# A change to a kernel

A Trainium2 kernel in raw Bass. Each change is traced through the code before it is run; then its result is given, and at the end why.

## The inputs

From the reference program:

~~~python
D_MODEL = 1024
BATCH = 1
SEQ = 1024
DEPTH = 1
DEC_BATCH = 1
DEC_SEQ = 1024
PAST_LEN = 128
N_META = 16
GRID_W = 64
Q_BLOCK = 128
ROPE_BASE = 10000.0
NORM_EPS = 1e-6
GQA_HEADS = D_MODEL // 128
GQA_KV_HEADS = GQA_HEADS // 4
GQA_HEAD_DIM = 64
MLA_HEADS = D_MODEL // 128
MLA_NOPE_DIM = 64
MLA_ROPE_DIM = 32
MLA_V_DIM = 64
MLA_Q_RANK = 3 * D_MODEL // 8
MLA_KV_RANK = D_MODEL // 4
N_EXPERTS = 16
CAPACITY_FACTOR = 2
EXPERT_FF = D_MODEL // 2
IN_SPLIT_SIZES = (
    GQA_HEADS * GQA_HEAD_DIM,
    GQA_KV_HEADS * GQA_HEAD_DIM,
    GQA_KV_HEADS * GQA_HEAD_DIM,
    MLA_Q_RANK,
    MLA_KV_RANK,
    MLA_ROPE_DIM,
    2 * D_MODEL,
)
IN_COLS = int(sum(IN_SPLIT_SIZES))
IN_SPLIT_IDX = tuple(int(i) for i in np.cumsum(IN_SPLIT_SIZES)[:-1])
kernel_name = 'hybrid_gqa_mla_ec_encoder'
_drawn_inputs = setup_inputs
def setup_inputs(seed: int = 0) -> dict:
    key = jax.random.key(seed)
    ks = jax.random.split(key, 24)
    f32 = jnp.float32
    def nrm(k, shape, scale):
        return jax.random.normal(k, shape, f32) * scale
    def gain(k, shape):
        return 1.0 + 0.05 * jax.random.normal(k, shape, f32)
    Dp = DEPTH
    return {
        'x_prompt': nrm(ks[0], (BATCH, SEQ, D_MODEL), 1.0),
        'x_sample': nrm(ks[1], (DEC_BATCH, DEC_SEQ, D_MODEL), 1.0),
        'meta_tokens': nrm(ks[2], (N_META, D_MODEL), 1.0),
        'attn_norm': gain(ks[3], (Dp, D_MODEL)),
        'w_in': nrm(ks[4], (Dp, D_MODEL, IN_COLS), D_MODEL ** -0.5),
        'gqa_q_norm': gain(ks[5], (Dp, GQA_HEAD_DIM)),
        'gqa_k_norm': gain(ks[6], (Dp, GQA_HEAD_DIM)),
        'mla_q_norm': gain(ks[7], (Dp, MLA_Q_RANK)),
        'mla_kv_norm': gain(ks[8], (Dp, MLA_KV_RANK)),
        'mla_w_uq': nrm(ks[9], (Dp, MLA_Q_RANK, MLA_HEADS * (MLA_NOPE_DIM + MLA_ROPE_DIM)), MLA_Q_RANK ** -0.5),
        'mla_w_ukv': nrm(ks[10], (Dp, MLA_KV_RANK, MLA_HEADS * (MLA_NOPE_DIM + MLA_V_DIM)), MLA_KV_RANK ** -0.5),
        'w_o_gqa': nrm(ks[11], (Dp, GQA_HEADS * GQA_HEAD_DIM, D_MODEL), (GQA_HEADS * GQA_HEAD_DIM) ** -0.5),
        'w_o_mla': nrm(ks[12], (Dp, MLA_HEADS * MLA_V_DIM, D_MODEL), (MLA_HEADS * MLA_V_DIM) ** -0.5),
        'w_out': nrm(ks[13], (Dp, D_MODEL, D_MODEL), D_MODEL ** -0.5),
        'ffn_norm': gain(ks[14], (Dp, D_MODEL)),
        'w_router': nrm(ks[15], (Dp, D_MODEL, N_EXPERTS), D_MODEL ** -0.5),
        'w_gate': nrm(ks[16], (Dp, N_EXPERTS, D_MODEL, EXPERT_FF), D_MODEL ** -0.5),
        'w_up': nrm(ks[17], (Dp, N_EXPERTS, D_MODEL, EXPERT_FF), D_MODEL ** -0.5),
        'w_down': nrm(ks[18], (Dp, N_EXPERTS, EXPERT_FF, D_MODEL), EXPERT_FF ** -0.5),
        'final_norm': gain(ks[19], (D_MODEL,)),
    }
def setup_inputs(seed=0):
    import zlib
    import numpy as np
    out = dict(_drawn_inputs(seed))
    spreads = {}
    factors = {'meta_tokens': 5.247,
     'attn_norm': 6.429,
     'gqa_q_norm': 8.0,
     'gqa_k_norm': 8.0,
     'mla_q_norm': 8.0,
     'mla_kv_norm': 6.921,
     'ffn_norm': 8.0}
    for name, (base, spread) in spreads.items():
        noise = np.random.default_rng([zlib.crc32(name.encode()), seed]).standard_normal(out[name].shape)
        drawn = base * np.exp(spread * noise) if base else spread * noise
        out[name] = __import__('jax').numpy.asarray(drawn.astype(out[name].dtype))
    for name, factor in factors.items():
        out[name] = (out[name] * factor).astype(out[name].dtype)
    return out
~~~

## The kernel

This version passes the check below. Parts that the changes do not touch are left out, as marked.

~~~python
import math
from contextlib import ExitStack
import concourse.bass as bass
from concourse import mybir
F32 = mybir.dt.float32
F32R = mybir.dt.float32r
I32 = mybir.dt.int32
U32 = mybir.dt.uint32
ALU = mybir.AluOpType
ACT = mybir.ActivationFunctionType
AX_X = mybir.AxisListType.X
P = 128
D = 1024
DK = D // P
GROUPS = 2
SEQ = 1024
META = 16
TOK = SEQ + META
XCH = SEQ // P
# ... lines 20 to 22 left out
HEADS = 8
# ... lines 24 to 28 left out
VD = 64
# ... lines 30 to 37 left out
CAP = 2 * TOK // E
# ... lines 39 to 46 left out
EARLY = 2 * (DK + 2 * (HEADS * HD // P)) * (TOK // 2)
QUADS = HEADS // KV
G_Q = QUADS * TOK
# ... lines 50 to 56 left out
        self.eng, self.sem, self.per_step, self.s, self.n = eng, sem, per_step, s, 0
# ... lines 58 to 80 left out
def scratch_tensors(nc):
    def t(name, shape):
        return nc.dram_tensor(name, shape, F32).ap()
    return dict(
        hn_t=t("hn_t", [2, GROUPS, P, DK, TOK]),
        lat_x=t("lat_x", [GROUPS, XCH, P, QRK + KVRK, P]),
        lat_meta=t("lat_meta", [GROUPS, P, QRK + KVRK, META]),
        kr_t=t("kr_t", [2, GROUPS, ROT, TOK]),
        gq_t=t("gq_t", [GROUPS, HEADS, P, TOK]),
        gk_t=t("gk_t", [2, GROUPS, KV, P, TOK]),
        gv=t("gv", [GROUPS, TOK, KV, 2 * HD]),
# ... lines 92 to 95 left out
        mv=t("mv", [GROUPS, TOK, HEADS, 2 * VD]),
        o_t=t("o_t", [2, 2, GROUPS, HEADS * HD, TOK]),
        mix_t=t("mix_t", [2, GROUPS, P, DK, TOK]),
        h_rows=t("h_rows", [GROUPS * TOK, D]),
        t_rows=t("t_rows", [GROUPS * TOK, D]),
        aff_t=t("aff_t", [GROUPS * E, TOK]),
# ... lines 102 to 109 left out
class Units:
    def __init__(self, nc, ctx, q0):
        self.spare = Region(nc, ctx, "spare", G_Q)
        self.q = [q0.at(0, "t_q0", [P, G_Q], F32R), self.spare.at(0, "t_q1", [P, G_Q], F32R)]
        self.k = ctx.enter_context(nc.sbuf_tensor("t_k", [P, 2, 2, TOK], F32R))
# ... lines 115 to 117 left out
    def load_qk(self, sp, scr, u):
# ... lines 119 to 121 left out
        if mla:
            half = slice(h % 2 * NOPE, h % 2 * NOPE + NOPE)
            turned = slice(h % 4 * ROT, h % 4 * ROT + ROT)
            for part in range(2):
                for which, tile in enumerate((q[0:QK_M, part * TOK:(part + 1) * TOK], k[0:QK_M, p, part, :])):
                    sp.dma_start(tile[0:NOPE, 0:SEQ].bitcast(F32).rearrange("p (i n) -> p i n", n=2 * P),
                                 scr["mqk_x"][part, g, :, half, which, h // 2, :].rearrange("i p n -> p i n")).then_inc(loaded, 16)
                    sp.dma_start(tile[0:NOPE, SEQ:TOK].bitcast(F32), scr["mqk_meta"][part, half, which, h // 2, :])\
                        .then_inc(loaded, 16)
                qr = q[NOPE:QK_M, part * TOK:(part + 1) * TOK]
                sp.dma_start(qr[:, 0:SEQ].bitcast(F32).rearrange("p (i n) -> p i n", n=2 * P),
                             scr["mrot_x"][part, g, :, turned, h // 4, :].rearrange("i p n -> p i n")).then_inc(loaded, 16)
                sp.dma_start(qr[:, SEQ:TOK].bitcast(F32), scr["mrot_meta"][part, turned, h // 4, :]).then_inc(loaded, 16)
                sp.dma_start(k[NOPE:QK_M, p, part, :].bitcast(F32), scr["kr_t"][part, g, :, :]).then_inc(loaded, 16)
        else:
# ... lines 137 to 139 left out
            sp.dma_start(q[:, 0:QUADS * SEQ].rearrange("p (h n) -> p h n", h=QUADS).bitcast(F32),
                         scr["gq_t"][g, heads, :, 0:SEQ].rearrange("h p n -> p h n")).then_inc(loaded, 16)
            sp.dma_start(q[:, QUADS * SEQ:G_Q].rearrange("p (h n) -> p h n", h=QUADS).bitcast(F32),
                         scr["gq_t"][g, heads, :, SEQ:TOK].rearrange("h p n -> p h n")).then_inc(loaded, 16)
    def load_v(self, sp, scr, u):
        mla, g, h = UNITS[u]
        p = u % 2
        values = scr["mv"] if mla else scr["gv"]
        sp.dma_start(self.v[:, p, 0:XCH, :].bitcast(F32),
                     values[g, 0:SEQ, h, :].rearrange("(i p) n -> p i n", p=P)).then_inc(self.v_loaded[p], 16)
        for at in (0, M_AT):
            sp.dma_start(self.v[at:at + META, p, XCH, :].bitcast(F32), values[g, SEQ:TOK, h, :]).then_inc(self.v_loaded[p], 16)
class LatentLoads:
    def __init__(self, nc, early):
# ... lines 154 to 157 left out
        self.loaded = [nc.alloc_semaphore("l_loaded0"), nc.alloc_semaphore("l_loaded1")]
# ... lines 159 to 166 left out
class MixLoads:
    WIDE = TOK // 2
    NB = 2
    W = WIDE // NB
    OK = HEADS * HD // P
    HALF_K = DK + OK
    GATES = TOKEN_COLS
    def __init__(self, nc, early, q0):
        self.first = early.at(0, "c_tokens0", [P, 2, DK + 2 * self.OK, self.WIDE], F32R)
# ... lines 176 to 182 left out
    def load_tokens(self, sp, scr, tile, t, b, k):
        g, h = t // 2, t % 2
        cols = slice(h * self.WIDE + b * self.W, h * self.WIDE + (b + 1) * self.W)
        for part in range(2):
# ... lines 187 to 200 left out
class ResidualLoads:
    def __init__(self, nc, late):
        self.mt0 = late.at(0, "r_mt0", [P, 2, DK, P], F32R)
        self.loaded = [nc.alloc_semaphore("r_loaded0"), nc.alloc_semaphore("r_loaded1")]
    def load_mixed(self, sp, scr, g):
        for part in range(2):
            sp.dma_start(self.mt0[:, part, :, :].bitcast(F32), scr["mix_t"][part, g, :, :, 0:P]).then_inc(self.loaded[0], 16)
def load_slab(sp, io, raw, e, j, loaded):
    one = bass.ds(e, 1)
    if j < FK:
        dst = raw[:, j % RAW, :].rearrange("p (a k n) -> p a k n", a=2, k=DK)
        for a, name in enumerate(("w_gate", "w_up")):
# ... lines 213 to 222 left out
def at_least(eng, semaphore, value):
    if not isinstance(value, int) or value > 0:
        eng.wait_ge(semaphore, value)
def wait_alone(eng, semaphore, value, passed):
    if not isinstance(value, int) or value > 0:
        eng.wait_ge(semaphore, value)
        eng.sem_inc(passed, 1)
def tile_index(s, g):
    return s // 2 if isinstance(s, int) else (s - g) // 2
def place(s, g):
    if isinstance(s, int) and s == STEPS - 1:
        return range(GROUPS), slice(SEQ, TOK)
# ... lines 235 to 239 left out
def steps(eng, body, before, after, left=0):
# ... lines 241 to 248 left out
class Fills:
    def __init__(self, kinds, before, after):
        order = [(kind, j + off) for j in range(-before, STEPS + after) for kind, off in kinds
                 if 0 <= j + off < STEPS]
        self.number = {key: n for n, key in enumerate(order)}
# ... lines 254 to 264 left out
def split_product(pe, out_of, k_tiles, hi_of, lo_of, w_hi, w_lo, spans, k_ready=None, between=None):
    for k in range(k_tiles):
        if k_ready:
            k_ready(k)
        for n, (left, right) in enumerate(((hi_of(k), w_hi), (hi_of(k), w_lo), (lo_of(k), w_hi))):
            for c, (lo, hi) in enumerate(spans):
# ... lines 271 to 275 left out
def project(nc, io, scr, block, ident, early, ahead):
    N = STEPS
    STAGED = 4
    with ExitStack() as ctx:
        def sb(name, shape, dt=F32):
            return ctx.enter_context(nc.sbuf_tensor("a_" + name, shape, dt))
        def sem(name):
            return nc.alloc_semaphore("a_" + name)
# ... lines 284 to 311 left out
        gain_loaded, const_loaded, sp_passed = sem("gain_loaded"), sem("const_loaded"), sem("sp_passed")
# ... lines 313 to 319 left out
        v_hi, v_split, pool_passed = sem("v_hi"), sem("v_split"), sem("pool_passed")
# ... lines 321 to 323 left out
        STORES = 16 * 7
# ... lines 325 to 332 left out
        def store_projected(eng, s, gg, g, cols, r):
            eng.dma_start(scr["gq_t"][gg, :, :, cols].rearrange("h p n -> p h n"),
                          q_st[:, :, 0:r].bitcast(F32)).then_inc(qkv_stored, 16)
            for part, tile in enumerate((kc_hi, kc_lo)):
# ... lines 337 to 342 left out
        def _(sp):
            def load_x(s, g):
                wait_alone(sp, hn_ready, s - 1, sp_passed)
# ... lines 346 to 358 left out
            sp.dma_start(table[:, :, :], io["rope"][0:SEQ, :].rearrange("(i p) c -> p i c", p=P)).then_inc(const_loaded, 16)
            sp.dma_start(q_gain[:, :], spread(io["mla_q_norm"][0, :], 0, P)).then_inc(const_loaded, 16)
            sp.dma_start(kv_gain[:, :], spread(io["mla_kv_norm"][0, :], 0, P)).then_inc(const_loaded, 16)
            for row, name in enumerate(("gqa_q_norm", "gqa_k_norm")):
                sp.dma_start(gain_rows[:, row, :], spread(io[name][0, :], 0, P)).then_inc(const_loaded, 16)
            sp.dma_start(meta_table[:, :], io["rope"][SEQ:TOK, :]).then_inc(const_loaded, 16)
            def body(j, parity):
# ... lines 366 to 368 left out
                if isinstance(j, int) and j == N - 3:
                    sp.wait_ge(piece_lo, DK)
                    ahead.load_weights(sp, io)
                    sp.wait_ge(qkv_stored, STORES * 3)
                    ahead.load_first(sp, scr)
                s, g = j + 1, 1 - parity
                if valid(s):
                    groups, cols = place(s, g)
                    r = rows_of(s)
                    wait_alone(sp, tp_lo, fill("hnT", s, g)[0] + 1, sp_passed)
                    for gg in groups:
                        for part, tile in enumerate((hn_hi, hn_lo)):
# ... lines 381 to 383 left out
                if valid(s):
                    groups, cols = place(s, g)
                    r = rows_of(s)
                    wait_alone(sp, tp_lo, fill("kcT", s, g)[0] + 1, sp_passed)
                    wait_alone(sp, v_split, s + 1, sp_passed)
                    wait_alone(sp, post_done, s + 1, sp_passed)
                    store_projected(sp, s, groups[0], g, cols, r)
            steps(sp, body, 1, 1, left=1)
            def finish(sp):
                body(N, N % 2)
                sp.wait_ge(qkv_stored, STORES * (N + 1))
# ... lines 395 to 398 left out
        def _(pe):
            def turn(kind, s, g, tiles):
# ... lines 401 to 404 left out
                for k, tile in enumerate(tiles):
# ... lines 406 to 443 left out
        def _(act):
# ... lines 445 to 457 left out
            def body(j, parity, halves=(0, 1)):
# ... lines 459 to 496 left out
                if valid(s) and 1 in halves:
                    at_least(act, qkv_stored, STORES * s)
                    copy_hi("qT", s, g, lambda r: q_st[:, :, 0:r], HEADS)
                    copy_hi("kcT", s, g, lambda r: kc_hi[:, :, 0:r], KV + 1)
                    if isinstance(s, int) and s == N - 1:
# ... lines 502 to 504 left out
                        store_projected(act, s, 1, g, slice(SEQ, TOK), META)
# ... lines 506 to 617 left out
        def _(pool):
            identity_matrix(pool, ident, ident_ready)
            def body(j, parity):
                s, g = j - 1, 1 - parity
                if valid(s):
# ... lines 623 to 625 left out
                    at_least(pool, qkv_stored, STORES * s)
                    v = proj[0:r, g, V0:CQ0].rearrange("p (h d) -> p h d", d=HD)
                    pool.sem_inc(pool_passed, 1)
# ... lines 629 to 633 left out
    return dict(rest=rest, multiplied=(proj_filled, N), evacuated=[(proj_act, N), (proj_dve, N)], head_sums=(post_chain, (N - 1) * POST_LINKS + 1),
                used_table=(post_done, N - 1), turned=(tp_lo, fill("kcT", N - 1, 0)[0] + 1),
                stored=lambda steps_done: (qkv_stored, STORES * steps_done),
                inputs_stored=[(hn_stored[0], 32 * ((N + 1) // 2 + 1)), (hn_stored[1], 32 * (N // 2))])
def latents(nc, io, scr, block, ident, early, ahead, projected, first_units, pads_ready):
    N = GROUPS * DOUBLES + 1
    PAIRS = HEADS // 2
    WIDE = 2 * P
    LATS = QRK + KVRK
    with ExitStack() as ctx:
        def sb(name, shape, dt=F32):
            return ctx.enter_context(nc.sbuf_tensor("l_" + name, shape, dt))
        def sem(name):
            return nc.alloc_semaphore("l_" + name)
# ... lines 648 to 652 left out
        m_words, v_words = 2 * PAIRS * WIDE, 2 * HEADS * 2 * VD
# ... lines 654 to 658 left out
        lat_hi[0], lat_lo[0] = sb("lat_hi0", [P, LATS, WIDE], F32R), sb("lat_lo0", [P, LATS, WIDE], F32R)
        raw[1] = sb("lat1", [P, 2, LATS, P])
        lat_hi[1], lat_lo[1] = sb("lat_hi1", [P, LATS, WIDE], F32R), sb("lat_lo1", [P, LATS, WIDE], F32R)
        m_hi = [early.at(hn_at, "l_m_hi0", [P, 2, PAIRS, WIDE], F32R), sb("m_hi1", [P, 2, PAIRS, WIDE], F32R)]
        m_lo = [early.at(hn_at + m_words, "l_m_lo0", [P, 2, PAIRS, WIDE], F32R), sb("m_lo1", [P, 2, PAIRS, WIDE], F32R)]
        vm = [early.at(hn_at + 2 * m_words, "l_vm0", [P, 2, HEADS, 2 * VD], F32R),
              early.at(proj_at, "l_vm1", [P, 2, HEADS, 2 * VD], F32R)]
        r_hi = [early.at(heads_at, "l_r_hi0", [P, 2, WIDE], F32R), early.at(heads_at + 2 * WIDE, "l_r_hi1", [P, 2, WIDE], F32R)]
# ... lines 667 to 672 left out
        r_lo = [spare.at(at + p * 2 * WIDE, f"l_r_lo{p}", [P, 2, WIDE], F32R) for p in range(2)]
        acc = ctx.enter_context(nc.psum_tensor("l_acc", [P, 8, 512], F32))
        Q, TURN, R, K, V = slice(0, 2), 2, 3, slice(4, 6), slice(6, 8)
        turn_acc = acc[:, TURN, :].rearrange("p (q n) -> p q n", q=2)
        table_loaded, table_scaled = sem("table_loaded"), sem("table_scaled")
        sp_passed, pool_passed = sem("sp_passed"), sem("pool_passed")
        piece_hi, piece_lo = sem("piece_hi"), sem("piece_lo")
        loaded, lat_split_hi, lat_split_lo = ahead.loaded, sem("lat_split_hi"), sem("lat_split_lo")
        r_filled, q_filled, k_filled, t_filled, v_filled = (
            sem("r_filled"), sem("q_filled"), sem("k_filled"), sem("t_filled"), sem("v_filled"))
        q_hi, k_hi, t_hi, v_hi = sem("q_hi"), sem("k_hi"), sem("t_hi"), sem("v_hi")
# ... lines 684 to 690 stand in the diff
            return [(0, META)] if s == N - 1 else [(0, P), (1, P)]
        def place_of(s):
            return s % 2, s // 2
        def splits_until(s):
            return sum(len(tiles(t)) for t in range(s + 1))
        def blocks(bank, n):
            return acc[:, bank, :].rearrange("p b (c n) -> p (b c) n", n=WIDE)[:, :, 0:n]
        weights = [(wr_hi, wr_lo, raw_uq, QK_M, NOPE, QK_M), (wq_hi, wq_lo, raw_uq, QK_M, 0, NOPE),
                   (wk_hi, wk_lo, raw_ukv, NOPE + VD, 0, NOPE), (wv_hi, wv_lo, raw_ukv, NOPE + VD, NOPE, NOPE + VD)]
# ... lines 700 to 708 left out
        def _(sp):
            def load(s):
                g, i = place_of(s)
                if s >= 2:
                    wait_alone(sp, lat_split_lo, splits_until(s - 2), sp_passed)
# ... lines 714 to 716 left out
                for t in range(2):
                    sp.dma_start(raw[s % 2][:, t, :, :], scr["lat_x"][g, 2 * i + t, :, :, :]).then_inc(loaded[s % 2], 16)
            def turned_home(name, s, part):
                if s == N - 1:
                    return scr[name + "_meta"][part]
                g, i = place_of(s)
                return scr[name + "_x"][part, g, i]
            def store_m(s, which, ready):
                wait_alone(sp, ready, s + 1, sp_passed)
# ... lines 726 to 746 stand in the diff
                .then_inc(table_loaded, 16)
            sp.dma_start(meta_table[:, :], io["rope"][SEQ:TOK, 2 * HD:]).then_inc(table_loaded, 16)
            wait_alone(sp, *projected["stored"](4), sp_passed)
            load(1)
            wait_alone(sp, *projected["stored"](STEPS - 1), sp_passed)
            load(2)
            projected["rest"]["sync"](sp)
            first_units.load_qk(sp, scr, 0)
            for s in range(N):
                store_m(s, 0, q_lo)
# ... lines 757 to 764 stand in the diff
        @block.tensor
        def _(pe):
            for evacuated, value in projected["evacuated"]:
                pe.wait_ge(evacuated, value)
            def by_rows(s, k0, k_tiles, w_hi, w_lo, cols, out_of):
                for t, r in tiles(s):
                    at = t * P
                    ins = split_product(pe, lambda c, w: out_of(t, r), k_tiles,
                                        lambda k: lat_hi[s % 2][:, k0 + k, at:at + r],
                                        lambda k: lat_lo[s % 2][:, k0 + k, at:at + r], w_hi, w_lo, [(0, cols)])
                return ins
            def by_columns(s, k0, k_tiles, w_hi, w_lo, out):
                n = width(s)
                for h in range(PAIRS):
                    for k in range(k_tiles):
                        whi, wlo = w_hi[:, k, h * P:(h + 1) * P], w_lo[:, k, h * P:(h + 1) * P]
                        xhi, xlo = lat_hi[s % 2][:, k0 + k, 0:n], lat_lo[s % 2][:, k0 + k, 0:n]
                        for m, (w, x) in enumerate(((whi, xhi), (whi, xlo), (wlo, xhi))):
# ... lines 783 to 788 left out
            for s in range(N):
                n = width(s)
# ... lines 791 to 793 left out
                by_rows(s, 0, QRK, wr_hi, wr_lo, HEADS * ROT, lambda t, r: acc[0:r, R, t * WIDE:(t + 1) * WIDE])\
# ... lines 795 to 805 left out
                at_least(pe, t_lo, s)
# ... lines 807 to 812 left out
                at_least(pe, v_lo, s)
                by_rows(s, QRK, KVRK, wv_hi, wv_lo, HEADS * VD, lambda t, r: acc[0:r, 6 + t, :]).then_inc(v_filled, 1)
        @block.scalar
        def _(act):
            head_squares, last_halves = projected["rest"]["scalar"]
            def split_latent(s):
                for n, (t, r) in enumerate(tiles(s)):
# ... lines 820 to 830 left out
            for s in range(N):
                n, p = width(s), s % 2
# ... lines 833 to 835 left out
                if s == 0:
                    act.wait_ge(*projected["head_sums"])
                    for landed, value in projected["inputs_stored"]:
                        act.wait_ge(landed, value)
                if s == 1:
                    act.wait_ge(*projected["stored"](STEPS + 1))
                at_least(act, stored[p], STORES * (s // 2))
                act.activation(m_hi[p][:, 0, :, 0:n], blocks(Q, n), ACT.Copy, scale=QK_M ** -0.5).then_inc(q_hi, 1)
                if s == 0:
                    last_halves()
                    split_latent(1)
# ... lines 847 to 852 stand in the diff
                r, c = (META, 1) if s == N - 1 else (P, 2)
                act.copy(vm[p][0:r, 0:c, :, 0:VD], acc[0:r, 6:6 + c, :].rearrange("p t (h d) -> p t h d", d=VD)).then_inc(v_hi, 1)
        @block.vector
        def _(dve):
            head_roots, last_heads, last_halves = projected["rest"]["vector"]
            def split_latent(s):
                before = splits_until(s - 1)
                for n, (t, r) in enumerate(tiles(s)):
                    dve.wait_ge(lat_split_hi, before + n + 1)
                    dve.tensor_tensor(lat_lo[s % 2][:, :, t * P:t * P + r], raw[s % 2][:, t, :, 0:r],
                                      lat_hi[s % 2][:, :, t * P:t * P + r].bitcast(F32), ALU.subtract).then_inc(lat_split_lo, 1)
            def split_weights(of):
                for n, (w, k) in enumerate(PIECES):
# ... lines 866 to 870 left out
            def rotate(s):
                dve.wait_ge(r_filled, s + 1)
                g, i = place_of(s)
                for t, r in tiles(s):
                    tab = meta_table[:, :] if s == N - 1 else table[:, 2 * i + t, :]
                    cos, sin = tab[0:r, 0:ROT], tab[0:r, ROT:2 * ROT]
                    row = acc[0:r, R, t * WIDE:(t + 1) * WIDE].rearrange("p (h c) -> p h c", h=HEADS)
# ... lines 878 to 894 left out
            for s in range(N):
                n, p = width(s), s % 2
# ... lines 897 to 905 left out
                dve.wait_ge(k_hi, s + 1)
                dve.tensor_tensor(m_lo[p][:, 1, :, 0:n], blocks(K, n), m_hi[p][:, 1, :, 0:n].bitcast(F32), ALU.subtract)\
                    .then_inc(k_lo, 1)
                dve.wait_ge(t_hi, s + 1)
                dve.tensor_tensor(r_lo[p][:, :, 0:n], turn_acc[:, :, 0:n], r_hi[p][:, :, 0:n].bitcast(F32), ALU.subtract)\
                    .then_inc(t_lo, 1)
                dve.wait_ge(v_hi, s + 1)
                r, c = (META, 1) if s == N - 1 else (P, 2)
                dve.tensor_tensor(vm[p][0:r, 0:c, :, VD:], acc[0:r, 6:6 + c, :].rearrange("p t (h d) -> p t h d", d=VD),
                                  vm[p][0:r, 0:c, :, 0:VD].bitcast(F32), ALU.subtract).then_inc(v_lo, 1)
# ... lines 916 to 927 stand in the diff
    MIXERS = 2
    CH = XCH + 1
    PER = 3
    RING = 3
    WIDE = PER * P
    PAIR = M_AT + META
    units = UNITS
    chunks = []
    for u, (mla, g, h) in enumerate(units):
# ... lines 937 to 940 left out
    N = len(chunks)
# ... lines 942 to 951 left out
    def width(b):
        return sum(rows(n) for n in range(b * PER, (b + 1) * PER))
# ... lines 954 to 957 left out
    order = [("meta_scores", 0)]
# ... lines 959 to 968 left out
    number = {kind: f for f, kind in enumerate(order)}
# ... lines 970 to 974 left out
    with ExitStack() as ctx:
        def sb(name, shape, dt=F32):
            return ctx.enter_context(nc.sbuf_tensor("t_" + name, shape, dt))
        def sem(name):
            return nc.alloc_semaphore("t_" + name)
        q, k, v = held.q, held.k, held.v
        pt_meta = sb("pt_meta", [P, 2, WIDE], F32R)
# ... lines 982 to 987 left out
        low_half, scales, summed = sb("low_half", [VD, 2, WIDE]), sb("scales", [VD, 2, WIDE]), sb("summed", [VD, 2, WIDE])
        out_hi, out_lo = sb("out_hi", [VD, 2, WIDE], F32R), sb("out_lo", [VD, 2, WIDE], F32R)
        probs = sb("probs", [P, 2, SEQ])
        pt_hi, pt_lo = sb("pt_hi", [P, 2, XCH, WIDE], F32R), sb("pt_lo", [P, 2, XCH, WIDE], F32R)
        s_ps = ctx.enter_context(nc.psum_tensor("t_s_ps", [P, 2, SEQ], F32))
# ... lines 993 to 995 left out
        stored = [sem("stored0"), sem("stored1")]
# ... lines 997 to 1008 left out
        for u, (mla, _, _) in enumerate(units):
# ... lines 1010 to 1013 left out
        def runs(b):
# ... lines 1015 to 1017 left out
            for n in range(b * PER, (b + 1) * PER):
# ... lines 1019 to 1021 left out
                elif r == P:
                    pieces = [(h * QUADS + start // SEQ, start % SEQ, r)]
                else:
                    pieces = [(h * QUADS + j, SEQ, META) for j in range(QUADS)]
# ... lines 1026 to 1031 left out
            return out
        stored_after = []
        for b in range(BLOCKS):
            store_total[b % 2] += 16 * MIXERS * len(runs(b))
            stored_after.append(store_total[b % 2])
        def edges(b):
            r = last_rows(b)
            return [(P, slice(0, PER))] if r == P else [(P, slice(0, PER - 1)), (r, slice(PER - 1, PER))]
        @block.sync
        def _(sp):
            def load_qk(u):
                if u == 1:
                    sp.wait_ge(*latents_done)
                if u >= 2:
                    sp.wait_ge(s_filled, first_chunk[u - 1])
                    sp.wait_ge(tp_filled, number["meta_scores", first_block[u - 1] - 1] + 1)
                if units[u][0] and not units[u - 1][0]:
                    for done, value in latents_landed:
                        sp.wait_ge(done, value)
                held.load_qk(sp, scr, u)
            def load_v(u):
                if u >= 2:
                    sp.wait_ge(o_filled, first_block[u - 1])
                held.load_v(sp, scr, u)
            def store(b):
                mla, g, _ = units[unit_of(b)]
                sp.wait_ge(out_done, b + 1)
                for head, to, w, at in runs(b):
                    for part, tile in enumerate((out_hi, out_lo)):
                        sp.dma_start(scr["o_t"][mla, part, g, head * HD:(head + 1) * HD, to:to + w],
                                     tile[:, b % 2, at:at + w].bitcast(F32)).then_inc(stored[b % 2], 16)
            last_unit = first_block[len(units) - 1]
            for b in range(BLOCKS):
# ... lines 1065 to 1075 left out
                if b == last_unit:
                    for gone in (last_unit - 2, last_unit - 1):
                        sp.wait_ge(stored[gone % 2], stored_after[gone])
# ... lines 1079 to 1085 left out
            for p in range(2):
                sp.wait_ge(stored[p], store_total[p])
        @block.tensor
        def _(pe):
# ... lines 1090 to 1095 left out
            def query(n, part):
                u, at, r = chunks[n]
                if units[u][0]:
                    return q[u % 2][0:QK_M, part * TOK + at:part * TOK + at + r]
# ... lines 1100 to 1109 left out
            def scores(n):
# ... lines 1111 to 1115 left out
                for at, (a, c) in enumerate(todo):
# ... lines 1117 to 1121 left out
            def meta_scores(b):
# ... lines 1123 to 1127 left out
                for i in range(PER):
# ... lines 1129 to 1131 left out
                    both = k[0:QK_M if mla else P, u % 2, :, SEQ:TOK]
                    out = tp[0:rows(n), f % RING, i * 2 * META:(i + 1) * 2 * META]
                    ins = pe.matmul(out.rearrange("p (a m) -> p a m", a=2), query(n, 0), both, start=True, stop=not mla)
                    if mla:
                        ins = pe.matmul(out[:, 0:META], query(n, 1), key(n, 0, SEQ, TOK), start=False, stop=True)
# ... lines 1137 to 1155 left out
            def values(b, tiles):
                u, w, p = unit_of(b), width(b), unit_of(b) % 2
# ... lines 1158 to 1203 left out
        def _(act):
# ... lines 1205 to 1238 left out
            def meta_rows(b):
                f, w = number["meta", b], width(b)
                act.wait_ge(tp_filled, f + 1)
                act.copy(pt_meta[0:PAIR, b % 2, 0:w], tp[0:PAIR, f % RING, 0:w]).then_inc(tp_act, 1)
            def evacuate(b):
                f, w = number["scales", b], width(b)
# ... lines 1245 to 1269 left out
        def _(dve):
# ... lines 1271 to 1295 left out
            def lo(n):
                b, i, r = n // PER, n % PER, rows(n)
                for half in range(2):
                    f = number["x", n, half]
                    dve.wait_ge(tp_act, f + 1)
                    if n == 0 and half == 0:
                        for done, value in latents_landed:
                            dve.wait_ge(done, value)
# ... lines 1304 to 1306 left out
            def sum_halves(b):
                w = width(b)
# ... lines 1309 to 1330 left out
        def _(pool):
# ... lines 1332 to 1373 left out
            def scale(b):
                w = width(b)
# ... lines 1376 to 1379 left out
            def split_hi(b):
                w = width(b)
                if b >= 2:
                    pool.wait_ge(stored[b % 2], stored_after[b - 2])
                pool.wait_ge(scaled, b + 1)
                pool.tensor_copy(out_hi[:, b % 2, 0:w], summed[:, b % 2, 0:w]).then_inc(out_hi_done, 1)
            def split_lo(b):
                w = width(b)
# ... lines 1388 to 1413 left out
    return dict(summed=(o_summed, BLOCKS), scaled_rows=(tp_act, number["scales", BLOCKS - 1] + 1), split=(out_done, BLOCKS),
                stored=[(stored[p], store_total[p]) for p in range(2)])
def mix(nc, io, scr, block, loads, attended, w_out, residual_loads):
    WIDE, NB, W, OK, HALF_K = loads.WIDE, loads.NB, loads.W, loads.OK, loads.HALF_K
    with ExitStack() as ctx:
        def sb(name, shape, dt=F32):
            return ctx.enter_context(nc.sbuf_tensor("c_" + name, shape, dt))
        def sem(name):
            return nc.alloc_semaphore("c_" + name)
        tokens = [loads.first, sb("tokens1", [P, 2, DK + 2 * OK, WIDE], F32R)]
# ... lines 1424 to 1428 left out
        out_hi, out_lo = sb("out_hi", [P, WIDE], F32R), sb("out_lo", [P, WIDE], F32R)
# ... lines 1430 to 1435 left out
        stored, sp_passed = sem("stored"), sem("sp_passed")
# ... lines 1437 to 1445 left out
        def _(sp):
            def load_pieces(t, m):
                for mixer in range(2):
                    n = 2 * (DK * t + m) + mixer
                    wait_alone(sp, piece_lo, n - 1, sp_passed)
# ... lines 1451 to 1455 left out
            for t in range(PASSES):
                def store(m):
                    n = DK * t + m
                    wait_alone(sp, lo_done, NB * (n + 1), sp_passed)
                    for part, tile in enumerate((out_hi, out_lo)):
                        sp.dma_start(scr["mix_t"][part, t // 2, :, bass.ds(m, 1), (t % 2) * WIDE:(t % 2 + 1) * WIDE]
                                     .rearrange("p o n -> p (o n)"), tile[:, :].bitcast(F32)).then_inc(stored, 16)
                for m in range(DK if t == PASSES - 1 else 3):
# ... lines 1464 to 1470 left out
                    else:
                        load_out(m)
                        if m == DK - 1:
                            sp.wait_ge(piece_lo, 2 * DK * PASSES)
                            sp.wait_ge(stored, 32 * DK)
# ... lines 1476 to 1483 left out
            sp.wait_ge(stored, 32 * DK * PASSES)
        @block.tensor
        def _(pe):
            def body(t, m, parity):
                n = DK * t + m
                for b in range(NB):
# ... lines 1490 to 1495 left out
                    for mixer in range(2):
                        if b == 0:
                            pe.wait_ge(piece_lo, 2 * n + 1 + mixer)
                        for k in range(DK):
                            for at, (w, part) in enumerate(((w_hi, 0), (w_hi, 1), (w_lo, 0))):
# ... lines 1501 to 1503 left out
                    for mixer in range(2):
                        pe.wait_ge(tokens_loaded[t % 2][b][1 + mixer], 32 * (t // 2 + 1))
                        for k in range(OK):
                            for at, (w, part) in enumerate(((w_hi, 0), (w_hi, 1), (w_lo, 0))):
# ... lines 1508 to 1513 left out
        def _(act):
# ... lines 1515 to 1524 left out
            def hi(t, m, b):
                n = NB * (DK * t + m) + b
                act.wait_ge(sum_done, n + 1)
                at_least(act, stored, 32 * (DK * t + m))
                act.copy(out_hi[:, b * W:(b + 1) * W], mixed[:, :]).then_inc(hi_done, 1)
            split_pieces(0, 0, 0)
            for landed, value in attended["stored"]:
                act.wait_ge(landed, value)
# ... lines 1533 to 1559 left out
        def _(dve):
# ... lines 1561 to 1578 left out
            for landed, value in attended["stored"]:
                dve.wait_ge(landed, value)
# ... lines 1581 to 1606 left out
def residual(nc, io, scr, block, ident, w_out, loads, mixed_done):
    N = STEPS
    BOTH = GROUPS * META
    with ExitStack() as ctx:
        def sb(name, shape, dt=F32):
            return ctx.enter_context(nc.sbuf_tensor("r_" + name, shape, dt))
        def sem(name):
            return nc.alloc_semaphore("r_" + name)
# ... lines 1615 to 1632 left out
        sp_passed, pe_passed = sem("sp_passed"), sem("pe_passed")
# ... lines 1634 to 1638 left out
        stored, aff_stored = [sem("stored0"), sem("stored1")], [sem("aff_stored0"), sem("aff_stored1")]
        def rows(s):
            return BOTH if isinstance(s, int) and s == N - 1 else P
        def row_range(s, g):
            if isinstance(s, int) and s == N - 1:
                return slice(GROUPS * SEQ, GROUPS * TOK)
            return bass.ds(g * SEQ + tile_index(s, g) * P, P)
        LOADS = 16 * 2
        @block.sync
        def _(sp):
            def load(s, g):
                wait_alone(sp, h_done, s - 1, sp_passed)
                if isinstance(s, int) and s == N - 1:
                    for gg in range(GROUPS):
                        for part in range(2):
                            sp.dma_start(mt[g][:, part, :, gg * META:(gg + 1) * META].bitcast(F32),
                                         scr["mix_t"][part, gg, :, :, SEQ:TOK]).then_inc(loaded[g], 16)
# ... lines 1656 to 1668 left out
            def body(j, parity):
# ... lines 1670 to 1673 left out
                if valid(s):
                    r = rows(s)
                    wait_alone(sp, h_done, s + 1, sp_passed)
                    sp.dma_start(scr["h_rows"][row_range(s, g), :], h[0:r, g, :]).then_inc(stored[g], 16)
                    wait_alone(sp, t_done, s + 1, sp_passed)
                    sp.dma_start(scr["t_rows"][row_range(s, g), :], t_tile[0:r, g, :]).then_inc(stored[g], 16)
                s, g = j - 3, 1 - parity
                if valid(s):
                    wait_alone(sp, at_copied, s + 1, sp_passed)
# ... lines 1683 to 1690 left out
            sp.wait_ge(stored[0], 32 * ((N + 1) // 2))
            sp.wait_ge(stored[1], 32 * (N // 2))
# ... lines 1693 to 1767 left out
        def _(dve):
            dve.wait_ge(gain_loaded, 16)
            def body(j, parity):
# ... lines 1771 to 1782 left out
                if valid(s):
# ... lines 1784 to 1786 left out
                    if not isinstance(s, int) or s >= 2:
                        dve.wait_ge(stored[g], 32 * tile_index(s, g))
# ... lines 1789 to 1797 left out
def choose(nc, io, scr, rows_t, gates_t, out_rows, w_raw, w_hi, w_lo):
    LISTS = GROUPS * E
    ROUNDS = (CAP + 7) // 8
    HALF = TOK // 2
    with ExitStack() as ctx:
        def sb(name, shape, dt=F32):
            return ctx.enter_context(nc.sbuf_tensor("s_" + name, shape, dt))
        def sem(name):
            return nc.alloc_semaphore("s_" + name)
# ... lines 1807 to 1815 left out
        loaded, ident_ready, chain, ready, filled, done = (sem("loaded"), sem("ident_ready"), sem("chain"), sem("ready"),
                                                           sem("filled"), sem("done"))
# ... lines 1818 to 1836 left out
        def _(dve):
# ... lines 1838 to 1858 left out
            dve.tensor_tensor(gates_t[:, :, :], front[:, 2:4, :], turned[0:HALF_CAP, 2:4, :], ALU.max).then_inc(done, 1)
# ... lines 1860 to 1864 left out
            dve.tensor_copy(rows_t[:, :, :], rows_f[:, :, :]).then_inc(done, 1)
            for g in range(GROUPS):
                last = g * E + E - 1
                dve.tensor_scalar(out_rows[:, :, g:g + 1], rows_f[:, :, last:last + 1], -float(g * SEQ), None, ALU.add)\
                    .then_inc(done, 1)
        @block.tensor
        def _(pe):
            pe.wait_ge(ident_ready, 2)
            pe.wait_ge(ready, 1)
            for k, tile in enumerate((column, top)):
# ... lines 1875 to 1893 left out
def experts(nc, io, scr, outs, rows_t, gates_t, out_rows, weights, raw, w_hi, w_lo):
    NT = 2 * GROUPS
    W = NT * HALF_CAP
    LATE_SLABS = {1: 3, 5: 4, 7: 5}
    with ExitStack() as ctx:
        def sb(name, shape, dt=F32):
            return ctx.enter_context(nc.sbuf_tensor("e_" + name, shape, dt))
        def sem(name):
            return nc.alloc_semaphore("e_" + name)
# ... lines 1903 to 1916 left out
        slab_hi, slab_lo, ident_ready, sp_passed = sem("slab_hi"), sem("slab_lo"), sem("ident_ready"), sem("sp_passed")
# ... lines 1918 to 1923 left out
        scattered, pool_passed, out_rows_copied = sem("scattered"), sem("pool_passed"), sem("out_rows_copied")
        gates_now, gates_copied = sb("gates_now", [HALF_CAP, 2, GROUPS]), sem("gates_copied")
        N = GROUPS * XCH
# ... lines 1927 to 1959 left out
        def _(sp):
            def body(e):
                for j in range(SLABS):
                    wait_alone(sp, slab_lo, slab_number(e, j) - RAW + 1, sp_passed)
# ... lines 1964 to 1980 left out
        def _(pe):
# ... lines 1982 to 1995 left out
            def gate_up(e):
# ... lines 1997 to 1999 left out
                for j in range(FK):
# ... lines 2001 to 2004 left out
                    for a in range(2):
                        for k in range(DK):
                            at = (a * DK + k) * P
                            for q, (w, t) in enumerate(((w_hi, x_hi), (w_hi, x_lo), (w_lo, x_hi))):
# ... lines 2009 to 2025 left out
            def down(e):
                def column_tile(m, parts):
                    for k in parts:
                        at = k * 512 + (m % 4) * P
                        for q, (w, t) in enumerate(((w_hi, h_hi), (w_hi, h_lo), (w_lo, h_hi))):
# ... lines 2031 to 2279 left out
        def _(pool):
            def gather(e):
                if not is_first(e):
                    wait_alone(pool, x_filled, DK * e, pool_passed)
                    wait_alone(pool, gathered_sem, 16 * NT * e, pool_passed)
                pool.tensor_copy(rows_now[:, :, :], columns(rows_t, e)).then_inc(rows_copied, 1)
                wait_alone(pool, rows_copied, e + 1, pool_passed)
# ... lines 2287 to 2291 left out
            def scatter(e):
                if not is_first(e):
                    wait_alone(pool, scattered, 16 * NT * e, pool_passed)
                pool.tensor_copy(rows_out[:, :, :], columns(rows_t, e)).then_inc(out_rows_copied, 1)
                wait_alone(pool, out_rows_copied, e + 1, pool_passed)
                each = isinstance(e, int) and e == E - 2
                for t in range(NT):
                    if t == 0 or each:
                        wait_alone(pool, y_act, NT * e + (t + 1 if each else NT), pool_passed)
                        wait_alone(pool, y_dve, NT * e + (t + 1 if each else NT), pool_passed)
# ... lines 2302 to 2313 left out
            wait_alone(pool, scattered, 16 * NT * (E - 1), pool_passed)
            wait_alone(pool, x_filled, DK * E, pool_passed)
            wait_alone(pool, row_loaded[N - 1], 16, pool_passed)
# ... lines 2317 to 2321 left out
            wait_alone(pool, row_stored, 16 * N, pool_passed)
            for t in range(NT):
                wait_alone(pool, fixed, t + 1, pool_passed)
                pool.indirect_dma_start(
                    out=outs[t // 2][0, :, :],
                    out_offset=bass.IndirectOffsetOnAxis(ap=out_rows[:, t % 2, t // 2:t // 2 + 1], axis=0),
                    in_=y[:, t, :], in_offset=None, bounds_check=SEQ - 1, oob_is_err=False).then_inc(fix_stored, 16)
            pool.wait_ge(fix_stored, 16 * NT)
def rope_table():
    import numpy as np
    grid = 64
    row = np.concatenate([np.repeat(np.arange(SEQ // grid), grid), np.full(META, -1)]).astype(np.float32)
    col = np.concatenate([np.tile(np.arange(grid), SEQ // grid), np.arange(META)]).astype(np.float32)
    parts = []
    for width in (HD, ROT):
        half = width // 4
# ... lines 2338 to 2346 left out
def row_map():
    import numpy as np
    g = np.repeat(np.arange(GROUPS), E)
    x_offset = SEQ * g - META
    meta_offset = GROUPS * SEQ + META * g
    front = np.stack([x_offset, meta_offset - x_offset], axis=1)
    back = np.stack([x_offset + TOK // 2, 0 * x_offset], axis=1)
    return np.concatenate([front, back]).astype(np.float32)
def build(nc, io, outs):
    scr = scratch_tensors(nc)
    with nc.cleanup_on_exit(), ExitStack() as ctx:
        block = ctx.enter_context(nc.Block())
        ident = ctx.enter_context(nc.sbuf_tensor("ident", [P, P], F32))
# ... lines 2360 to 2365 left out
        with ExitStack() as held_ctx:
            held, pads_ready = Units(nc, held_ctx, late), nc.alloc_semaphore("t_pads_ready")
            queries_done, done, landed = latents(nc, io, scr, block, ident, early, ahead, projected, held, pads_ready)
            attended = attention(nc, io, scr, block, ident, held, queries_done, done, landed, mix_loads)
# ... lines 2370 to 2381 left out
def kernel(**inputs):
# ... lines 2383 to 2390 left out
    for name, a in arrays.items():
        io[name] = nc.dram_tensor("in_" + name, a.shape, mybir.dt.from_np(a.dtype), kind="ExternalInput").ap()
    outs = [nc.dram_tensor(f"out_{g}", (1, SEQ, D), F32, kind="ExternalOutput").ap() for g in range(GROUPS)]
# ... lines 2394 to 2396 left out
~~~

## The check

Each version is built for the chip and then run in the instruction-level simulator with its race detector on. The run must end, and the outputs must be finite and agree with the reference within bounds. A version can fail by a data race, a semaphore race, a deadlock, NaN or inf, wrong values, a read of memory that it has not written, or a refusal by the build. The simulator fills memory that was never written with NaN and refuses most reads of bytes that still belong to an earlier tile.

## Change 1, to the kernel above

~~~diff
--- before.py
+++ after.py
@@ -684,7 +684,8 @@
         q_lo, k_lo, t_lo, v_lo = sem("q_lo"), sem("k_lo"), sem("t_lo"), sem("v_lo")
         rope_chain, rope_done = sem("rope_chain"), sem("rope_done")
         stored, mv_stored = [sem("stored0"), sem("stored1")], [sem("mv_stored0"), sem("mv_stored1")]
-        STORES = 16 * 6
+        r_stored = [sem("r_stored0"), sem("r_stored1")]
+        STORES = 16 * 4
         def width(s):
             return META if s == N - 1 else WIDE
         def tiles(s):
@@ -726,21 +727,6 @@
                 for part, tile in enumerate((m_hi, m_lo)):
                     sp.dma_start(turned_home("mqk", s, part)[:, which, :, :],
                                  tile[s % 2][:, which, :, 0:width(s)].bitcast(F32)).then_inc(stored[s % 2], 16)
-            def store_r(s):
-                wait_alone(sp, t_lo, s + 1, sp_passed)
-                for part, tile in enumerate((r_hi, r_lo)):
-                    sp.dma_start(turned_home("mrot", s, part), tile[s % 2][:, :, 0:width(s)].bitcast(F32))\
-                        .then_inc(stored[s % 2], 16)
-            def store_v(s):
-                wait_alone(sp, v_lo, s + 1, sp_passed)
-                if s == N - 1:
-                    for g in range(GROUPS):
-                        sp.dma_start(scr["mv"][g, SEQ:TOK, :, :], vm[s % 2][0:META, 0, :, :].bitcast(F32))\
-                            .then_inc(mv_stored[s % 2], 16)
-                    return
-                g, i = place_of(s)
-                sp.dma_start(scr["mv"][g, i * WIDE:(i + 1) * WIDE, :, :].rearrange("(t p) h n -> p t (h n)", p=P),
-                             vm[s % 2][:, :, :, :].bitcast(F32).rearrange("p t h n -> p t (h n)")).then_inc(mv_stored[s % 2], 16)
             wait_alone(sp, *projected["multiplied"], sp_passed)
             wait_alone(sp, *projected["used_table"], sp_passed)
             sp.dma_start(table[:, :, :], io["rope"][0:SEQ, 2 * HD:].rearrange("(i p) c -> p i c", p=P))\
@@ -757,8 +743,6 @@
                 if s + 3 < N:
                     load(s + 3)
                 store_m(s, 1, k_lo)
-                store_r(s)
-                store_v(s)
                 if s == 0:
                     sp.wait_ge(pads_ready, 2)
                     first_units.load_v(sp, scr, 0)
@@ -847,6 +831,7 @@
                 act.wait_ge(k_filled, s + 1)
                 act.copy(m_hi[p][:, 1, :, 0:n], blocks(K, n)).then_inc(k_hi, 1)
                 act.wait_ge(t_filled, s + 1)
+                at_least(act, r_stored[p], 32 * (s // 2))
                 act.copy(r_hi[p][:, :, 0:n], turn_acc[:, :, 0:n]).then_inc(t_hi, 1)
                 act.wait_ge(v_filled, s + 1)
                 at_least(act, mv_stored[p], 16 * (s // 2))
@@ -916,12 +901,36 @@
             link.end()
         @block.gpsimd
         def _(pool):
+            def turned_home(name, s, part):
+                if s == N - 1:
+                    return scr[name + "_meta"][part]
+                g, i = place_of(s)
+                return scr[name + "_x"][part, g, i]
+            def store_r(s):
+                wait_alone(pool, t_lo, s + 1, pool_passed)
+                for part, tile in enumerate((r_hi, r_lo)):
+                    pool.dma_start(turned_home("mrot", s, part), tile[s % 2][:, :, 0:width(s)].bitcast(F32))\
+                        .then_inc(r_stored[s % 2], 16)
+            def store_v(s):
+                wait_alone(pool, v_lo, s + 1, pool_passed)
+                if s == N - 1:
+                    for g in range(GROUPS):
+                        pool.dma_start(scr["mv"][g, SEQ:TOK, :, :], vm[s % 2][0:META, 0, :, :].bitcast(F32))\
+                            .then_inc(mv_stored[s % 2], 16)
+                    return
+                g, i = place_of(s)
+                pool.dma_start(scr["mv"][g, i * WIDE:(i + 1) * WIDE, :, :].rearrange("(t p) h n -> p t (h n)", p=P),
+                             vm[s % 2][:, :, :, :].bitcast(F32).rearrange("p t h n -> p t (h n)")).then_inc(mv_stored[s % 2], 16)
             pool.wait_ge(*projected["multiplied"])
             for p in range(2):
                 pool.memset(first_units.v[:, p, XCH, :].bitcast(F32), 0.0).then_inc(pads_ready, 1)
+            for s in range(N):
+                store_r(s)
+                store_v(s)
             wait_alone(pool, v_lo, N, pool_passed)
     done = (v_lo, N)
     landed = ([(stored[p], STORES * ((N - p + 1) // 2)) for p in range(2)]
+              + [(r_stored[p], 32 * ((N - p + 1) // 2)) for p in range(2)]
               + [(mv_stored[0], 16 * ((N + 1) // 2 + 1)), (mv_stored[1], 16 * (N // 2))])
     return (q_lo, N), done, landed
 def attention(nc, io, scr, block, ident, held, queries_done, latents_done, latents_landed, mix_loads):
~~~

### Trace

1. The diff, hunk by hunk.
   - Hunk 1: adds semaphores `r_stored[0..1]`; `STORES` in `latents` falls from 96 to 64.
   - Hunk 2: removes `store_r` and `store_v` from the sync body. They read `r_hi`, `r_lo`, `vm` and write `mrot_x`, `mrot_meta`, `mv`.
   - Hunk 3: removes their two calls from the sync loop.
   - Hunk 4: ScalarE gains `at_least(act, r_stored[p], 32 * (s // 2))` before the copy into `r_hi`.
   - Hunk 5: gpsimd gains `turned_home`, both stores (on `pool_passed`), a loop over `s`, and `landed` gains the `r_stored` totals.

2. Counts. The change needs N; `N = GROUPS * DOUBLES + 1`, and the last step covers the META rows. With `WIDE = 256` and 1024 rows per group, DOUBLES is taken as 4, so N = 9, with steps 0 to 8.
   - `stored[p]`: `store_m` runs twice per step with two DMAs each, 4 x 16 = 64, which equals the new `STORES`. Totals are 64 x 5 = 320 for p = 0 and 64 x 4 = 256 for p = 1, matching `STORES * ((N - p + 1) // 2)`.
   - `r_stored[p]`: two DMAs per step, 32. Totals are 160 and 128, matching `32 * ((N - p + 1) // 2)`.
   - `mv_stored[0]`: steps 0, 2, 4, 6 give 64, and step 8 gives 32 more, 96 = 16 x 6. `mv_stored[1]`: 64 = 16 x 4. All totals close.

3. Is a slot overwritten while its store is still in flight inside `latents`? At s = 0 and 1 the new wait asks for 0 and is skipped. At s = 4 (p = 0) it asks for 64, which needs steps 0 and 2 in full. Step 4's own stores are issued only after `t_lo` reaches 5, so no later increment can fill the count. `r_lo` is written by VectorE after `dve.wait_ge(t_hi, s + 1)`, and `t_hi` is raised by the ScalarE copy behind the new wait; both parts of the old store are counted in the 32. At s = 8 the wait asks for 128, steps 0 to 6. For `vm`, `at_least(act, mv_stored[p], 16 * (s // 2))` still stands before `v_hi`, and the VectorE half waits on `v_hi`. The `m_hi`/`m_lo` wait on `stored[p]` asks 64 x (s // 2), exactly the two `store_m` calls of earlier steps. These reuses are closed.

4. Does each store see written data? `wait_alone(pool, t_lo, s + 1, pool_passed)` follows VectorE's subtract, which itself follows `t_hi`, so both `r_hi` and `r_lo` are complete. `wait_alone(pool, v_lo, s + 1, pool_passed)` does the same for `vm`. Reads follow writes.

5. Can the loop lock up? Pool first waits on `projected["multiplied"]`, memsets the pads and raises `pads_ready` to 2, then enters the loop. Sync at s = 0 waits for `pads_ready` 2, which precedes every pool wait on `t_lo`. ScalarE at s = 2 waits for step 0's `r_stored`, which depends only on `t_lo` 1. `v_lo` at s waits for no later store. No cycle in the printed lines.

6. Legality. The DMAs carry the same SBUF and DRAM patterns as before with equal dtypes after `.bitcast(F32)`, no transpose, so the gpsimd queue may issue them. `turned_home` is redefined in the pool body, and `place_of` and `width` are in the enclosing scope. Two more semaphores are allocated; the total cannot be formed from the printed lines.

7. The waits that leave with the sync block: later sync DMAs used to come after the stores on one queue. Which later writers reuse `r_hi`, `r_lo` or `vm`? `r_lo` is `spare.at(at + p * 2 * WIDE, f"l_r_lo{p}", ...)`. `Units` creates `self.spare = Region(nc, ctx, "spare", G_Q)` and places `self.spare.at(0, "t_q1", [P, G_Q], F32R)` over all of its G_Q = 4 x 1040 = 4160 words. The line binding `spare` in `latents` is left out, but `latents` receives `first_units`, and the printed guard in `attention` for `u == 1` agrees with the overlay. So both `r_lo` tiles lie inside `t_q1`.

8. Who writes `t_q1` first, and behind what? `attention`'s sync `load_qk(1)` runs `if u == 1: sp.wait_ge(*latents_done)`, and `latents_done` is `(v_lo, N)`. That count is raised by VectorE's last subtract into `vm`. It says that no engine writes or reads `r_lo` any more; it says nothing of the DMA reading `r_lo`. The second test, `if units[u][0] and not units[u - 1][0]`, waits on `latents_landed` only where an MLA unit follows a GQA one. Unit 0's queries and keys are loaded ahead of the loop over `s`, before the `mqk` rows exist, so it is GQA. With KV = HEADS // QUADS = 2, taking QUADS = 4 from `G_Q`'s per-unit heads, several GQA units exist and the change of kind probably comes later than u = 1; the list itself is left out. If unit 1 is GQA, nothing waits on `r_stored`.

9. Was this ordered before? `store_r(8)` was issued on the sync queue ahead of `load_qk(1)` on that same queue. The Trainium skill's DMA page states that on one queue of one engine a later descriptor's completion guarantees that earlier ones have finished reading, though not writing. The old case was a read followed by a write, the favourable direction, though that page limits it to one SDMA engine.

10. Now by hand: s = 8, p = 0. VectorE raises `t_lo` to 9; pool, once past `store_v(7)`, issues the reads of `r_hi[0]` and `r_lo[0]`. Meanwhile TensorE, ScalarE and VectorE finish the 16-row value step and raise `v_lo` to 9. Sync, having issued `store_m(8, 1, k_lo)`, passes `v_lo >= 9` and issues the q load of unit 1, which covers `r_lo[0]`. Pool may not even have issued `store_r(8)` by then. `store_r(7)`'s read of `r_lo[1]` is no better: step 8 uses p = 0, and no wait asks for step 7's `r_stored` before `landed`. The two queues share no order and no semaphore, so the DMA read and the DMA write conflict.

11. Remaining places. `mrot` and `mv` reads by MLA units sit behind `latents_landed`, which now has `r_stored`; `lo(0)` also waits on it. `r_hi` and `vm` lie in `early`, whose next printed user is `c_tokens0`, much later. No further fault is seen.

12. Forecast: the counts, data flow and progress hold, but the move to the gpsimd queue drops the ordering between the last `r_lo` stores and `load_qk(1)`'s write of `t_q1`. The race detector should report that pair on SBUF. The residual doubt is the unprinted binding of `spare`, the unit order and lines 1065-1075.

Verdict before the run: it fails with a data race (chance of passing: 9 in 100).

### Result

The version failed with a data race.

~~~text
RaceCondition: Single-core race (core 0)
WRITE(t_q1_2440) without proper synchronization with prior op READ(l_r_lo1_2453) that updates l_r_stored1 to 128, but this WRITE only waited on l_r_stored1 >= 96. Both are SDMA packets (numbered per (queue, engine) ring, over the whole run, in the order their producers registered them): prior is packets on SWDGE queue 0 (qPoolDynamic) engines 0,1,2,3,4,5,6,7,8,9,10,11,12,13,14,15 (#22 on engine 0); current is packets on HWDGE queue of SP (qSPDynamicHW) engines 0,1,2,3,4,5,6,7,8,9,10,11,12,13,14,15 (#256 on engine 0): different DMA queues, and nothing but a waited semaphore orders packets acros [cut]
Prior Instruction I-4023 :  PL DMACopy out=[dt.float32@mrot_x_set+983040:[[512, 128], [1, 512]]] in=[dt.float32@l_r_lo1_2453_set:[[512, 128], [1, 512]]] queue=qPoolDynamic mode=Copy oob_is_err=True cce_op=AluOpType.bypass single_packet=False ant_dge_precooked=False  update:S[l_r_stored1]+=16
Current Instruction I-4042 :  SP DMACopy out=[dt.float32@t_q1_2440_set:[[4160, 128], [1024, 4], [1, 1024]]] in=[dt.float32@gq_t_set+532480:[[1040, 128], [133120, 4], [1, 1024]]] queue=qSPDynamicHW mode=Copy oob_is_err=True cce_op=AluOpType.bypass single_packet=False ant_dge_precooked=True  update:S[t_qk_loaded1]+=16
  F
~~~

## Trying a fix

Step 10 found it: the prior read of `l_r_lo1` is step 7's store, raising `l_r_stored1` to 128; the SP write to `t_q1` has only 96 behind it. Hunk 5's queue move set it off. `load_qk(1)` needs completed stores, which `latents_landed` counts.

~~~diff
--- before.py
+++ after.py
@@ -1052,4 +1052,6 @@
                 if u == 1:
                     sp.wait_ge(*latents_done)
+                    for done, value in latents_landed:
+                        sp.wait_ge(done, value)
                 if u >= 2:
                     sp.wait_ge(s_filled, first_chunk[u - 1])
~~~

Before unit 1's first write, SP waits for final totals: 160 and 128 on `r_stored`, 320 and 256 on `stored`, 96 and 64 on `mv_stored`. No later increment can fill them early, and no store needs unit 1, so no cycle is seen. The same wait covers SP's later writes into the early region. A second race hidden behind this one, in a left-out line, is the main risk, and a small one. Chance of passing: 88 in 100.

The patched version passed the check.

The pass confirms that the added wait closes the reported race and that nothing in the check fails behind it; the patched version was not run on a chip. It cures the fault and keeps both stores on gpsimd. It also waits for `stored` and `mv_stored`, which the `r_lo` conflict does not need, so unit 1's query load is ordered behind more stores than the fault requires. What the forecast says of SP's writes into the early region rests partly on left-out lines.

## Why change 1 failed

The rule comes from the message and the Trainium skill's DMA page: as the message puts it, "nothing but a waited semaphore orders packets" on different DMA queues, and `v_lo` counts compute instructions. Before the change both DMAs used the sync queue, where within one ring a later packet's write comes after an earlier packet's read; nothing is ordered between the rings of different engines. A chip could store query data as rotary rows, depending on timing (not run).

The trace in hindsight. Steps 8 to 10 decided it. Step 10 worked the example on step 8's `r_lo[0]`, but also named "`store_r(7)`'s read of `r_lo[1]`", the pair reported.

Two slips. Step 5: step 0's `r_stored` "depends only on `t_lo` 1"; Pool must first pass `pool.wait_ge(*projected["multiplied"])` and the memsets. Step 8: "nothing waits on `r_stored`"; ScalarE's waits on earlier counts are inherited through `v_lo`, and only the last store of each slot lacks a wait.

Step 2's N, step 7's binding of `spare` and step 8's unit kinds rested on left-out lines. The message settles the overlay for `l_r_lo1`, and unit 1 as GQA: 532480 = 4 x 133120, so heads 4 to 7 of group 0. The patched version leaves the unit order as it was and puts the wait at `u == 1`.

To carry over. When a store moves to another DMA queue, find every later DMA on another queue that overwrites its source bytes under any name, and check that it is ordered behind the store's completion, for example by a wait for its full completion count, made by its own issuing engine or inherited through a chain of waits. A wait on the compute engine's last step does not by itself cover the DMA's read; it does where the waits that engine has made or inherited cover the DMA's completion.
